# A change to a kernel

A Trainium2 kernel in Tile. Each change is traced through the code before it is run; then its result is given, and at the end why.

## The inputs

From the reference program:

~~~python
D_MODEL = 1024
BATCH = 1
SEQ = 128
DEPTH = 2
DEC_BATCH = 1
DEC_SEQ = 512
PAST_LEN = 128
GRID_W = 64
ATTN_BLOCK = 128
WINDOW = 128
SGU_CHUNK = 128
RET_CHUNK = 128
HEAD_DIM = 64
GROUP_WIDTH = D_MODEL // 4
A_HEADS = GROUP_WIDTH // HEAD_DIM
A_KV_HEADS = A_HEADS // 2
A_GROUP = A_HEADS // A_KV_HEADS
B_HEADS = 4
B_HEAD_DIM = GROUP_WIDTH // B_HEADS
C_HEADS = 4
C_HEAD_DIM = GROUP_WIDTH // C_HEADS
D_GROUPS = 4
D_GROUP_DIM = GROUP_WIDTH // D_GROUPS
POOL_WINDOWS = (2, 4, 8, 16)
D_FF = 2816
CONV_W = 3
ROPE_BASE = 10000.0
LN_EPS = 1e-5
NEG_INF = -1e30
SPLIT_SIZES = (GROUP_WIDTH, A_KV_HEADS * HEAD_DIM, A_KV_HEADS * HEAD_DIM,
               GROUP_WIDTH, GROUP_WIDTH,
               GROUP_WIDTH, GROUP_WIDTH, GROUP_WIDTH, GROUP_WIDTH, GROUP_WIDTH,
               GROUP_WIDTH)
IN_WIDTH = sum(SPLIT_SIZES)
kernel_name = "hybrid_prefix_diffusion_step"
F32 = jnp.float32
_first_inputs = setup_inputs
_narrow_inputs = setup_inputs
~~~

The reference program's inputs, by name, type and shape:

~~~text
x_prompt: float32 [1, 128, 1024]
x_sample: float32 [1, 512, 1024]
cache_attn_k: float32 [1, 2, 128, 2, 64]
cache_attn_v: float32 [1, 2, 128, 2, 64]
state_ret: float32 [1, 2, 2, 4, 64, 64]
c: float32 [1, 1024]
c_ctx: float32 [1024]
w_ada: float32 [2, 1024, 6144]
b_ada: float32 [2, 6144]
w_in: float32 [2, 1024, 2560]
w_out: float32 [2, 1024, 1024]
attn_sink: float32 [2, 4]
sgu_norm_w: float32 [2, 256]
sgu_norm_b: float32 [2, 256]
sgu_ws: float32 [2, 4, 128, 128]
sgu_bs: float32 [2, 4, 128]
ret_decay: float32 [2, 2, 4]
ret_gn_w: float32 [2, 2, 256]
pool_w: float32 [2, 4, 64, 64]
pool_scale: float32 [2, 256]
ffn_up: float32 [2, 1024, 5632]
ffn_conv_w: float32 [2, 3, 5632]
ffn_conv_b: float32 [2, 5632]
ffn_down: float32 [2, 2816, 1024]
ln_w: float32 [2, 2, 1024]
ln_b: float32 [2, 2, 1024]
~~~

## The kernel

This version passes the check below. Parts that the changes do not touch are left out, as marked.

~~~python
import math
from contextlib import ExitStack
import concourse.bass as bass
import concourse.tile as tile
from concourse import mybir
from concourse._compat import with_exitstack
F32 = mybir.dt.float32
F32R = mybir.dt.float32r
AF = mybir.ActivationFunctionType
ALU = mybir.AluOpType
AX = mybir.AxisListType
P = 128
D = 1024
KD = D // P
DEPTH = 2
NLAT = 512
DFF = 2816
KF = DFF // P
HD = 64
EPS = 1e-5
ALPHA = (2.0 * DEPTH) ** 0.25
SPLITS = (256, 128, 128, 256, 256, 256, 256, 256, 256, 256, 256)
OFFS = [sum(SPLITS[:i]) for i in range(len(SPLITS))]
O_QA, O_KA, O_VA, O_UB, O_VB, O_QC, O_KC, O_VC, O_GF, O_GB, O_PD = OFFS
POOL_WINDOWS = (2, 4, 8, 16)
W = 642
NT = 5
SPLIT_COL = 386
UW = 664
C_ID, C_BD, C_MASK, C_RELF, C_TRIF, C_RELB, C_TRIB = 0, 128, 256, 768, 896, 1024, 1152
C_IQ, C_KC, C_COS, C_SIN, C_PF = 1280, 1536, 1538, 2050, 2562
C_N = 2594
def tcol(t):
    return 0 if t == 0 else 130 + (t - 1) * P
def cond_of(t):
    return 0 if t == 0 else 1
def make_consts():
    import numpy as np
    f32 = np.float32
    c = np.zeros((P, C_N), f32)
    i = np.arange(P)
    c[:, C_ID:C_ID + P] = np.eye(P, dtype=f32)
    c[:, C_BD:C_BD + P] = np.where(i[:, None] // HD == i[None, :] // HD, f32(1.0 / HD), f32(0))
    c[:, C_MASK:C_MASK + P] = np.where(i[None, :] >= i[:, None], f32(0), f32(-1e30))
    c[:, C_MASK + 3 * P:C_MASK + 4 * P] = np.where(i[None, :] <= i[:, None], f32(0), f32(-1e30))
    rel = (i[None, :] - i[:, None]).astype(f32)
    c[:, C_RELF:C_RELF + P] = np.maximum(rel, 0)
    c[:, C_TRIF:C_TRIF + P] = np.where(rel >= 0, f32(0.125), f32(0))
    c[:, C_RELB:C_RELB + P] = np.maximum(-rel, 0)
    c[:, C_TRIB:C_TRIB + P] = np.where(rel <= 0, f32(0.125), f32(0))
    c[:, C_IQ:C_IQ + P] = (i + 1).astype(f32)[None, :]
    c[:, C_IQ + P:C_IQ + 2 * P] = (P - i).astype(f32)[None, :]
    c[:, C_KC] = (P - 1 - i).astype(f32)
    c[:, C_KC + 1] = i.astype(f32)
    half = HD // 2
    freqs = (f32(10000.0) ** (-np.arange(0, half, 2, dtype=f32) / f32(half))).astype(f32)
    t = np.arange(NLAT)
    for p in range(P):
        d = p % HD
        pos = (t // 64 if d < half else t % 64).astype(f32)
        ang = (pos * freqs[d % 16]).astype(f32)
        c[p, C_COS:C_COS + NLAT] = np.cos(ang).astype(f32)
        s = np.sin(ang).astype(f32)
        c[p, C_SIN:C_SIN + NLAT] = -s if (d % half) < 16 else s
    for g, win in enumerate(POOL_WINDOWS):
        n = P
        tt = np.arange(n)
        cnt = np.minimum(tt + win // 2, n) - np.maximum(tt - win // 2, 0)
        fac = (f32(win) / cnt.astype(f32)).astype(f32)
        rows = slice((g % 2) * HD, (g % 2) * HD + HD)
        b = C_PF + (g // 2) * 16
        c[rows, b:b + 8] = fac[:8][None, :]
        c[rows, b + 8:b + 16] = fac[-8:][None, :]
    return c
@with_exitstack
def kernel_body(
    ctx, tc, x_prompt, x_sample, cache_k, cache_v, state_ret, c_lat, c_ctx,
    w_ada, b_ada, w_in, w_out, attn_sink, sgu_nw, sgu_nb, sgu_ws, sgu_bs, ret_decay, ret_gn_w,
    pool_w, pool_scale, ffn_up, ffn_conv_w, ffn_conv_b, ffn_down, ln_w, ln_b, consts,
    y_prompt, y_sample, new_k, new_v, new_s,
):
    nc = tc.nc
    V, S, G, T = nc.vector, nc.scalar, nc.gpsimd, nc.tensor
    load, side = nc.sync.dma_start, nc.scalar.dma_start
    NW, NU = 12, 24
    one = ctx.enter_context(tc.tile_pool(name="one", bufs=1))
    par = ctx.enter_context(tc.tile_pool(name="par", bufs=2))
    stg = ctx.enter_context(tc.tile_pool(name="stg", bufs=2))
    wp = ctx.enter_context(tc.tile_pool(name="wp", bufs=NW))
    up = ctx.enter_context(tc.tile_pool(name="up", bufs=NU))
    sm = ctx.enter_context(tc.tile_pool(name="sm", bufs=8))
    pp = ctx.enter_context(tc.tile_pool(name="pp", bufs=8, space=bass.MemoryType.PSUM))
    drm = ctx.enter_context(tc.tile_pool(name="drm", bufs=2, space=bass.MemoryType.DRAM))
    cnt = [0]
    def nm(p):
        cnt[0] += 1
        return f"{p}{cnt[0]}"
    def unit(shape, name="u"):
        u = up.tile([P, UW], F32, tag="u", name=nm(name))[:, 0:math.prod(shape[1:])]
        if len(shape) == 3:
            u = u.rearrange("p (a b) -> p a b", b=shape[2])
        elif len(shape) == 4:
            u = u.rearrange("p (a b c) -> p a b c", b=shape[2], c=shape[3])
        return u
    def small(n, name="s"):
        return sm.tile([P, n], F32, tag=f"s{n}", name=nm(name))
    def bank(n=512, name="m"):
        return pp.tile([P, 512], F32, tag="m", name=nm(name))[:, 0:n]
    ident = one.tile([P, P], F32, name="ident")
    bd = one.tile([P, P], F32, name="bd")
    epsb = one.tile([P, 1], F32, name="epsb")
    mhalf = one.tile([P, 4], F32, name="mhalf")
    zero = one.tile([P, 2 * KD], F32, name="zero")
    hh = one.tile([P, KD, W], F32R, name="hh")
    hl = one.tile([P, KD, W], F32R, name="hl")
    y8 = one.tile([P, KD, W], F32, name="y8")
    cs = one.tile([P, KD, 2], F32, name="cs")
    scT = one.tile([P, KD, 32], F32, name="scT")
    hhf = hh.bitcast(F32)
    side(out=cs[:, :, 0], in_=c_ctx.rearrange("(p k) -> p k", k=KD))
    side(out=cs[:, :, 1], in_=c_lat[0].rearrange("(p k) -> p k", k=KD))
    side(out=ident, in_=consts[:, C_ID:C_ID + P])
    V.memset(scT, 0.0)
    V.memset(epsb, EPS)
    V.memset(mhalf, -0.5)
    V.memset(zero, 0.0)
    S.activation(out=scT[:, :, 0:2], in_=cs, func=AF.Silu)
    for h in (hh, hl):
        V.tensor_copy(out=h[:, :, 128:130], in_=zero.rearrange("p (k c) -> p k c", c=2))
    class Cols:
        n = 2
        def __init__(self, src, c0, regroup=False):
            self.src, self.c0, self.regroup = src, c0, regroup
        def dma(self):
            self.st = stg.tile([P, KD, 256], F32, tag="st", name=nm("st"))
            load(out=self.st, in_=self.src[:, self.c0:self.c0 + 256].rearrange("(k p) c -> p k c", p=P))
        def view(self, u):
            if self.regroup:
                v = self.st.rearrange("p k (kv g d) -> p k kv g d", kv=2, g=2)[:, :, :, u, :]
                return v, (KD, P), lambda w: w.rearrange("p k (kv d) -> p k kv d", kv=2)
            return self.st[:, :, u * P:(u + 1) * P], (KD, P), None
    class Vals(Cols):
        def view(self, u):
            return self.st[:, 4 * u:4 * u + 4, :], (4, 256), None
    class Rows:
        def __init__(self, chunks):
            self.chunks, self.n = chunks, len(chunks) // 2
        def dma(self):
            self.st = stg.tile([P, 4, 512], F32, tag="st", name=nm("st"))
            for j, pieces in enumerate(self.chunks):
                for p0, p1, ap in pieces:
                    load(out=self.st[p0:p1, j, :], in_=ap)
        def view(self, u):
            return self.st[:, 2 * u:2 * u + 2, :], (2, 512), None
    class AdaStage:
        n = 0
        def __init__(self, l, b, k):
            self.l, self.b, self.k = l, b, k
        def dma(self):
            self.st = stg.tile([P, 4, 512], F32, tag="st", name=nm("st"))
            wv = w_ada[self.l].rearrange("(p k) (j n) -> k p j n", k=KD, n=512)
            load(out=self.st, in_=wv[self.k][:, 4 * self.b:4 * self.b + 4, :])
    def split(view, shape, sub, eng):
        wh = wp.tile([P] + list(shape), F32R, tag="w", name=nm("wh"))
        wl = wp.tile([P] + list(shape), F32R, tag="w", name=nm("wl"))
        oh, of, ol = wh, wh.bitcast(F32), wl
        if sub is not None:
            oh, of, ol = sub(oh), sub(of), sub(ol)
        S.activation(out=oh, in_=view, func=AF.Copy)
        eng.tensor_tensor(out=ol, in0=view, in1=of, op=ALU.subtract)
        return wh, wl
    class Stream:
        NB = 2
        def __init__(self):
            self.stages, self.i_dma, self.i_split, self.u_split = [], 0, 0, 0
            self.ready, self.live, self.ada = [], 0, {}
            self.pool_share = 0
        def add(self, *st):
            self.stages += st
        def start(self):
            while self.i_dma < min(self.NB, len(self.stages)):
                self.stages[self.i_dma].dma()
                self.i_dma += 1
        def _done(self):
            if self.i_dma < len(self.stages):
                self.stages[self.i_dma].dma()
                self.i_dma += 1
        def advance(self, limit=99):
            while self.i_split < len(self.stages) and limit > 0:
                st = self.stages[self.i_split]
                if self.i_split >= self.i_dma:
                    break
                if isinstance(st, AdaStage):
                    ada_step(st)
                    self.i_split += 1
                    self._done()
                    limit -= 1
                    continue
                if self.live >= NW // 2:
                    break
                self.cnt = getattr(self, "cnt", 0) + 1
                eng = G if self.pool_share and self.cnt % self.pool_share == 0 else V
                self.ready.append(split(*st.view(self.u_split), eng))
                self.live += 1
                limit -= 1
                self.u_split += 1
                if self.u_split == st.n:
                    self.i_split += 1
                    self.u_split = 0
                    self._done()
        def take(self):
            if not self.ready:
                self.advance()
            return self.ready.pop(0)
        def free(self, n=1, limit=99):
            self.live -= n
            self.advance(limit)
    ws = Stream()
    class Ada:
        pass
    adas = {}
    def ada_new(l):
        a = Ada()
        a.modT = par.tile([P, 4, KD, 2], F32, tag="modT", name=nm("modT"))
        a.scratch = drm.tile([2, 2, D], F32, tag="gs", name=nm("gs"))
        adas[l] = a
    def ada_step(st):
        l, b, k = st.l, st.b, st.k
        if l not in adas:
            ada_new(l)
        a = adas[l]
        if k == 0:
            a.row = unit([P, 512], name="row")
            G.memset(a.row, 0.0)
            src = b_ada[l, 2048 * b:2048 * (b + 1)].rearrange("(j n) -> j n", n=512)
            for j in range(4):
                side(out=a.row[32 * j:32 * j + 2, :], in_=src[j].partition_broadcast(2))
            a.ps = bank(name="ada")
        for j in range(4):
            T.matmul(a.ps[32 * j:32 * j + 32, :], scT[:, k, :], st.st[:, j, :],
                     start=(k == 0), stop=(k == KD - 1), tile_position=(0, 32 * j))
        if k == KD - 1:
            V.tensor_tensor(out=a.row, in0=a.ps, in1=a.row, op=ALU.add)
            pending.append(lambda: ada_finish(a, b))
    pending = []
    def flush():
        while pending:
            pending.pop(0)()
    def ada_finish(a, b):
        for gate, j0 in {0: [], 1: [(0, 0)], 2: [(1, 2)]}[b]:
            for jj in range(2):
                j = j0 + jj
                side(out=a.scratch[gate, :, jj * 512:(jj + 1) * 512], in_=a.row[32 * j:32 * j + 2, :])
        pt = bank(name="adaT")
        ptv = pt.rearrange("p (q j c) -> p q j c", q=4, j=4)
        for q in range(4):
            T.transpose(pt[:, q * P:(q + 1) * P], a.row[:, q * P:(q + 1) * P], ident)
        for j0, s in {0: [(0, 0), (2, 1)], 1: [(2, 2)], 2: [(0, 3)]}[b]:
            for jj in range(2):
                V.tensor_copy(out=a.modT[:, s, 4 * jj:4 * jj + 4, :], in_=ptv[:, :, j0 + jj, 0:2])
    def gate_tiles(a, gate, h):
        out = []
        for cnd in range(2):
            g = unit([P, 512], name="gate")
            side(out=g, in_=a.scratch[gate, cnd, h * 512:(h + 1) * 512].partition_broadcast(P))
            out.append(g)
        return out
    def params(l):
        rows = unit([P, P], name="prow")
        side(out=rows[0:16, :], in_=ln_w[l].rearrange("a (m p) -> (a m) p", p=P))
        side(out=rows[16:32, :], in_=ln_b[l].rearrange("a (m p) -> (a m) p", p=P))
        side(out=rows[32:34, :], in_=pool_scale[l].rearrange("(m p) -> m p", p=P))
        side(out=rows[34:38, :], in_=ret_gn_w[l].rearrange("a (m p) -> (a m) p", p=P))
        cr = unit([P, 2, P], name="crow")
        side(out=cr[0:88, 0, :], in_=ffn_conv_w[l, 0:2].rearrange("t (f p) -> (t f) p", p=P))
        side(out=cr[0:44, 1, :], in_=ffn_conv_w[l, 2].rearrange("(f p) -> f p", p=P))
        side(out=cr[44:88, 1, :], in_=ffn_conv_b[l].rearrange("(f p) -> f p", p=P))
        pt = bank(name="prT")
        T.transpose(pt[:, 0:38], rows[0:38, :], ident[0:38, 0:38])
        T.transpose(pt[:, 128:216], cr[0:88, 0, :], ident[0:88, 0:88])
        T.transpose(pt[:, 256:344], cr[0:88, 1, :], ident[0:88, 0:88])
        prm = par.tile([P, 38], F32, tag="prm", name=nm("prm"))
        cwT = par.tile([P, 4, 44], F32, tag="cwT", name=nm("cwT"))
        V.tensor_copy(out=prm, in_=pt[:, 0:38])
        V.tensor_copy(out=cwT[:, 0:2, :], in_=pt[:, 128:216].rearrange("p (t f) -> p t f", t=2))
        V.tensor_copy(out=cwT[:, 2:4, :], in_=pt[:, 256:344].rearrange("p (t f) -> p t f", t=2))
        return prm, cwT
    def mods(a, prm_ln, which):
        sh, sc = a.modT[:, 2 * which], a.modT[:, 2 * which + 1]
        s = par.tile([P, KD, 2], F32, tag=f"ms{which}", name=nm("ms"))
        V.tensor_scalar(out=s, in0=sc, scalar1=1.0, scalar2=None, op0=ALU.add)
        if prm_ln is None:
            return s, sh
        w, bb = prm_ln
        bcol = par.tile([P, KD, 2], F32, tag=f"mb{which}", name=nm("mb"))
        V.tensor_tensor(out=bcol, in0=s, in1=bb.unsqueeze(2).to_broadcast([P, KD, 2]), op=ALU.mult)
        V.tensor_tensor(out=bcol, in0=bcol, in1=sh, op=ALU.add)
        V.tensor_tensor(out=s, in0=s, in1=w.unsqueeze(2).to_broadcast([P, KD, 2]), op=ALU.mult)
        return s, bcol
    def rstd_of(var, name="rs"):
        v = small(1, name + "v")
        V.tensor_scalar(out=v, in0=var, scalar1=EPS, scalar2=None, op0=ALU.add)
        r = small(1, name)
        G.tensor_tensor(out=r, in0=v, in1=mhalf[:, 0:1], op=ALU.pow)
        return r
    xs = {}
    res = {}
    stats = {}
    def load_res(src, h):
        for t in range(NT):
            x = unit([P, 512], name="xr")
            side(out=x, in_=src(t)[:, h * 512:(h + 1) * 512])
            xs[t, h] = x
    def resid(t, h, ps, gates, scaled):
        x = xs[t, h]
        tmp = unit([P, 512], name="rt")
        V.tensor_tensor(out=tmp, in0=ps, in1=gates[cond_of(t)], op=ALU.mult)
        if scaled:
            G.tensor_tensor(out=x, in0=x, in1=tmp, op=ALU.add)
        else:
            V.scalar_tensor_tensor(out=x, in0=x, scalar=ALPHA, in1=tmp, op0=ALU.mult, op1=ALU.add)
        if h == 0:
            stats[t] = sm.tile([P, 2, 6], F32, tag="bn", name=nm("bn"))
        V.bn_stats(out=stats[t][:, h, :], in_=x)
    def norm(t):
        mv = small(2, "mv")
        V.bn_aggr(out=mv, in_=stats[t])
        r = rstd_of(mv[:, 1:2])
        nb = small(1, "nb")
        V.scalar_tensor_tensor(out=nb, in0=mv[:, 0:1], scalar=-1.0, in1=r, op0=ALU.mult, op1=ALU.mult)
        S.activation(out=xs[t, 0], in_=xs[t, 0], func=AF.Identity, scale=r, bias=nb)
        V.tensor_scalar(out=xs[t, 1], in0=xs[t, 1], scalar1=mv[:, 0:1], scalar2=r,
                        op0=ALU.subtract, op1=ALU.mult)
    def ln_bcast(l, i, alpha):
        out = []
        for src in (ln_w, ln_b):
            hs = []
            for h in range(2):
                u = unit([P, 512], name="lnb")
                side(out=u, in_=src[l, i, h * 512:(h + 1) * 512].partition_broadcast(P))
                if alpha:
                    G.tensor_scalar(out=u, in0=u, scalar1=ALPHA, scalar2=None, op0=ALU.mult)
                hs.append(u)
            out.append(hs)
        return out
    def affine(t, lnwb, dst, engs):
        lw, lb = lnwb
        for h in range(2):
            x = xs.pop((t, h))
            engs[h].tensor_tensor(out=x, in0=x, in1=lw[h], op=ALU.mult)
            engs[h].tensor_tensor(out=x, in0=x, in1=lb[h], op=ALU.add)
            side(out=dst(t)[:, h * 512:(h + 1) * 512], in_=x)
    def to_h(t, sb):
        s, b = sb
        c = cond_of(t)
        c0 = tcol(t)
        pts = []
        for half in range(2):
            pt = bank(name="hT")
            for q in range(4):
                T.transpose(pt[:, q * P:(q + 1) * P], xs[t, half][:, q * P:(q + 1) * P], ident)
            pts.append(pt)
        for half in range(2):
# ... lines 364 to 368 left out
            ks = slice(4 * half, 4 * half + 4)
            S.activation(out=hh[:, ks, c0:c0 + P], in_=h32, func=AF.Copy)
            V.tensor_tensor(out=hl[:, ks, c0:c0 + P], in0=h32, in1=hhf[:, ks, c0:c0 + P], op=ALU.subtract)
    GA, GB = (0, SPLIT_COL), (SPLIT_COL, W)
    def fm_mm(u, lo, hi):
        wh, wl = u
        ps = bank(hi - lo, name="fm")
        for k in range(KD):
            T.matmul(ps, wh[:, k, :], hh[:, k, lo:hi], start=(k == 0), stop=False)
            T.matmul(ps, wl[:, k, :], hh[:, k, lo:hi], start=False, stop=False)
            T.matmul(ps, wh[:, k, :], hl[:, k, lo:hi], start=False, stop=(k == KD - 1))
        return ps
    class Mix:
        pass
    def attn_setup(m, l):
        m.mask = unit([P, 512], name="mask")
        side(out=m.mask, in_=consts[:, C_MASK:C_MASK + 512])
        m.cos = unit([P, 512], name="cos")
        side(out=m.cos, in_=consts[:, C_COS:C_COS + 512])
        m.sin = unit([P, 512], name="sin")
        side(out=m.sin, in_=consts[:, C_SIN:C_SIN + 512])
        m.sink = par.tile([P, 4], F32, tag="sink", name=nm("sink"))
        side(out=m.sink, in_=attn_sink[l].partition_broadcast(P))
        ckv = unit([P, 3, P], name="ckv")
        side(out=ckv[:, 0, :], in_=cache_k[0, l].rearrange("s k d -> s (k d)"))
        side(out=ckv[:, 1, :], in_=cache_v[0, l].rearrange("s k d -> s (k d)"))
        m.ck, m.cv, m.ckT = ckv[:, 0, :], ckv[:, 1, :], ckv[:, 2, :]
    def attn_setup2(m):
        pt = bank(P, name="ckT")
        T.transpose(pt, m.ck, ident)
        V.tensor_copy(out=m.ckT, in_=pt)
    def ret_setup(m, l):
        rt = unit([P, 512], name="reltri")
        side(out=rt, in_=consts[:, C_RELF:C_RELF + 512])
        iq = unit([P, 258], name="iq")
        side(out=iq, in_=consts[:, C_IQ:C_IQ + 258])
        dec = par.tile([P, 8], F32, tag="dec", name=nm("dec"))
        side(out=dec, in_=ret_decay[l].rearrange("a h -> (a h)").partition_broadcast(P))
        s0s = []
        for d in range(2):
            s0 = sm.tile([P, 2, HD], F32, tag="S", name=nm("S"), bufs=10)
# ... lines 410 to 412 left out
        ab = small(8, "ab")
        V.tensor_scalar(out=ab, in0=dec, scalar1=-1.0, scalar2=None, op0=ALU.mult)
        V.tensor_tensor(out=ab, in0=ab, in1=dec, op=ALU.min)
        tt = small(8, "tt")
        S.activation(out=tt, in_=ab, func=AF.Exp)
        yield
        q = small(8, "q")
        V.tensor_scalar(out=q, in0=tt, scalar1=2.0, scalar2=None, op0=ALU.add)
        V.reciprocal(out=q, in_=q)
        V.tensor_tensor(out=q, in0=q, in1=tt, op=ALU.mult)
        z = small(8, "z")
        V.tensor_tensor(out=z, in0=q, in1=q, op=ALU.mult)
        acc = small(8, "acc")
        V.tensor_scalar(out=acc, in0=z, scalar1=1.0 / 17, scalar2=1.0 / 15, op0=ALU.mult, op1=ALU.add)
        for n in (13, 11, 9, 7, 5, 3, 1):
            V.tensor_tensor(out=acc, in0=acc, in1=z, op=ALU.mult)
            V.tensor_scalar(out=acc, in0=acc, scalar1=1.0 / n, scalar2=None, op0=ALU.add)
        V.scalar_tensor_tensor(out=acc, in0=acc, scalar=2.0, in1=q, op0=ALU.mult, op1=ALU.mult)
        lgb = par.tile([P, 8], F32, tag="lgb", name=nm("lgb"))
        V.tensor_scalar(out=lgb, in0=dec, scalar1=0.0, scalar2=None, op0=ALU.min)
        V.tensor_tensor(out=lgb, in0=lgb, in1=acc, op=ALU.subtract)
        lgp = par.tile([P, 4], F32, tag="lgp", name=nm("lgp"))
        lv = lgb.rearrange("p (m a) -> p m a", a=2)
        V.tensor_copy(out=lgp[0:64, :], in_=lv[0:64, :, 0])
        V.tensor_copy(out=lgp[64:128, :], in_=lv[64:128, :, 1])
        m.st = [{}, {}]
        for d in range(2):
            s0 = s0s[d]
            sums = small(2, "ssum")
            V.tensor_reduce(out=sums, in_=s0, axis=AX.X, op=ALU.add)
            V.tensor_scalar(out=sums, in0=sums, scalar1=1.0 / HD, scalar2=None, op0=ALU.mult)
            V.tensor_tensor(out=s0, in0=s0, in1=sums.unsqueeze(2).to_broadcast([P, 2, HD]), op=ALU.subtract)
            m.st[d][1 if d == 0 else 4] = s0
        yield
        m.D = []
        for d in range(2):
            Dt = unit([P, 4, P], name="Dt")
            for h in range(4):
                S.activation(out=Dt[:, h, :], in_=rt[:, d * 256:d * 256 + P], func=AF.Exp,
                             scale=lgb[:, d * 4 + h:d * 4 + h + 1])
            G.tensor_tensor(out=Dt, in0=Dt,
                            in1=rt[:, d * 256 + P:d * 256 + 2 * P].unsqueeze(1).to_broadcast([P, 4, P]),
# ... lines 455 to 462 left out
        m.cd = par.tile([P, 4], F32, tag="cd", name=nm("cd"))
        S.activation(out=m.cd, in_=lgp, func=AF.Exp, scale=float(P))
        m.kd = par.tile([P, 8], F32, tag="kd", name=nm("kd"))
# ... lines 466 to 468 left out
        V.tensor_scalar(out=m.kd, in0=m.kd, scalar1=0.125, scalar2=None, op0=ALU.mult)
    def sgu_setup(m, l):
        w = unit([P, 4, P], name="ws")
        side(out=w, in_=sgu_ws[l].rearrange("h i j -> i h j"))
# ... lines 473 to 476 left out
        side(out=m.nwb[:, 0, :], in_=sgu_nw[l].partition_broadcast(P))
        side(out=m.nwb[:, 1, :], in_=sgu_nb[l].partition_broadcast(P))
# ... lines 479 to 483 left out
        S.activation(out=m.wsT, in_=pt.rearrange("p (h i) -> p h i", h=4), func=AF.Copy)
    def pool_setup(m, l):
        m.pw = par.tile([P, 2, HD], F32, tag="pw", name=nm("pw"))
        side(out=m.pw, in_=pool_w[l].rearrange("(t a) c d -> (a c) t d", a=2))
        m.pf = par.tile([P, 2, 2, 8], F32, tag="pf", name=nm("pf"))
        side(out=m.pf, in_=consts[:, C_PF:C_PF + 32].rearrange("p (t e c) -> p t e c", t=2, e=2))
    SWAP = [(i + 16) % 32 for i in range(32)]
    def rope(m, raw):
        sw = unit([P, NLAT], name="sw")
        V.stream_shuffle(out=sw, in_=raw[:, 130:W], mask=SWAP)
        V.tensor_tensor(out=sw, in0=sw, in1=m.sin, op=ALU.mult)
        G.tensor_tensor(out=raw[:, 130:W], in0=raw[:, 130:W], in1=m.cos, op=ALU.mult)
        V.tensor_tensor(out=raw[:, 130:W], in0=raw[:, 130:W], in1=sw, op=ALU.add)
# ... lines 497 to 504 left out
        side(out=new_v[0, l].rearrange("s k d -> s (k d)"), in_=m.v[:, 0, :])
# ... lines 506 to 508 left out
        S.activation(out=ko, in_=pt, func=AF.Copy)
        side(out=new_k[0, l].rearrange("s k d -> s (k d)"), in_=ko)
    def attn_block(m, t):
# ... lines 512 to 545 left out
        V.scalar_tensor_tensor(out=nm4, in0=mx, scalar=0.125, in1=m.sink, op0=ALU.mult, op1=ALU.max)
        es = small(4, "es")
        V.tensor_tensor(out=es, in0=m.sink, in1=nm4, op=ALU.subtract)
        V.tensor_scalar(out=nm4, in0=nm4, scalar1=-1.0, scalar2=None, op0=ALU.mult)
        yield
        S.activation(out=es, in_=es, func=AF.Exp)
# ... lines 552 to 555 left out
        V.tensor_tensor(out=sums, in0=sums, in1=es, op=ALU.add)
        V.reciprocal(out=sums, in_=sums)
# ... lines 558 to 560 left out
        for kv in range(2):
            yield
            for b0 in range(0, nb, 2):
# ... lines 564 to 569 left out
                PT = unit([P, len(bs_) * 256], name="PTs")
# ... lines 571 to 584 left out
        S.activation(out=y8[:, 0:2, c0:c0 + P], in_=po.rearrange("p (g q) -> p g q", g=2), func=AF.Copy)
    def tm_mm(t, units):
        ps = bank(256, name="tm")
        c0 = tcol(t)
        for k in range(KD):
            wh, wl = units[k // 4]
            T.matmul(ps, hh[:, k, c0:c0 + P], wh[:, k % 4, :], start=(k == 0), stop=False)
            T.matmul(ps, hh[:, k, c0:c0 + P], wl[:, k % 4, :], start=False, stop=False)
            T.matmul(ps, hl[:, k, c0:c0 + P], wh[:, k % 4, :], start=False, stop=(k == KD - 1))
        return ps
    def vb_out(m, t, ps):
        bn = sm.tile([P, 6], F32, tag="bn1", name=nm("bn1"))
        V.bn_stats(out=bn, in_=ps)
        mv = small(2, "mv")
        V.bn_aggr(out=mv, in_=bn)
# ... lines 600 to 603 left out
        V.tensor_scalar(out=v, in0=ps, scalar1=mv[:, 0:1], scalar2=r, op0=ALU.subtract, op1=ALU.mult)
        G.tensor_tensor(out=v, in0=v, in1=m.nwb[:, 0, :], op=ALU.mult)
        G.tensor_tensor(out=v, in0=v, in1=m.nwb[:, 1, :], op=ALU.add)
# ... lines 607 to 619 left out
        V.tensor_reduce(out=sums, in_=pv, axis=AX.X, op=ALU.add)
        V.tensor_scalar(out=sums, in0=sums, scalar1=1.0 / HD, scalar2=None, op0=ALU.mult)
        V.tensor_tensor(out=v.rearrange("p (h e) -> p h e", h=4), in0=pv,
                        in1=sums.unsqueeze(2).to_broadcast([P, 4, HD]), op=ALU.subtract)
# ... lines 624 to 637 left out
    def sgu_gate(p, ps, lo, hi):
        for a, b in ((lo, min(hi, P)), (max(lo, 130), hi)):
            if a < b:
                V.tensor_tensor(out=y8[:, 2 + p, a:b], in0=ps[:, a - lo:b - lo], in1=y8[:, 2 + p, a:b], op=ALU.mult)
    def ret_step(m, d, t, kv):
        s1 = sm.tile([P, 2, HD], F32, tag="S", name=nm("S"), bufs=10)
        for p in range(2):
            V.scalar_tensor_tensor(out=s1[:, p, :], in0=m.st[d][t][:, p, :],
                                   scalar=m.cd[:, d * 2 + p:d * 2 + p + 1],
                                   in1=kv[:, p, :], op0=ALU.mult, op1=ALU.add)
        return s1
    def ret_states(m, l):
        kvp = {}
        prev = None
        def products(t, kt, dirs):
# ... lines 653 to 671 left out
            elif t > 1:
                kk = sm.tile([P, 2, HD], F32, tag="S", name=nm("KV"), bufs=10)
# ... lines 674 to 731 left out
        S.activation(out=sq, in_=po, func=AF.Square)
        on = unit([P, 2, 2, P], name="on")
        S.activation(out=on, in_=po.rearrange("p (m d i) -> p m d i", m=2, d=2), func=AF.Copy)
# ... lines 735 to 738 left out
        S.activation(out=rs, in_=pv, func=AF.Sqrt, bias=epsb)
        V.reciprocal(out=rs, in_=rs)
        V.tensor_tensor(out=on, in0=on, in1=rs.rearrange("p (m d i) -> p m d i", m=2, d=2), op=ALU.mult)
# ... lines 742 to 746 left out
    def pool_in(ps_a, ps_b):
        x = unit([P, 664], name="px")
        for a, b in ((0, 8), (136, 144), (656, 664)):
            G.memset(x[:, a:b], 0.0)
        S.activation(out=x[:, 8:136], in_=ps_a[:, 0:P], func=AF.Copy)
        S.activation(out=x[:, 144:400], in_=ps_a[:, 130:386], func=AF.Copy)
        S.activation(out=x[:, 400:656], in_=ps_b, func=AF.Copy)
        return x
    def pool_mix(m, prm, pt, x):
        n = 664
        lo, hi = 1, n
        s = unit([P, n], name="p2")
        G.tensor_tensor(out=s[:, 1:n], in0=x[:, 0:n - 1], in1=x[:, 1:n], op=ALU.add)
# ... lines 760 to 791 left out
    def lane(*gens):
        lanes.append(list(gens))
    def tick():
        flush()
        for ln in list(lanes):
# ... lines 797 to 805 left out
            if not ln:
                lanes.remove(ln)
    def mixers(l, m, prm):
        attn_setup(m, l)
        pool_setup(m, l)
# ... lines 811 to 813 left out
        for i in range(4):
            us.append(ws.take())
            ps = fm_mm(us[i], *GA)
            S.activation(out=raws[i][:, 0:SPLIT_COL], in_=ps, func=AF.Copy)
            yield "start"
        attn_setup2(m)
        lane(ret_setup(m, l))
        for i in range(4):
            ps = fm_mm(us[i], *GB)
            S.activation(out=raws[i][:, SPLIT_COL:W], in_=ps, func=AF.Copy)
            if i < 3:
                rope(m, raws[i])
# ... lines 826 to 828 left out
        def keep(o):
            u = ws.take()
            ps = fm_mm(u, *GA)
            S.activation(out=o[:, 0:SPLIT_COL], in_=ps, func=AF.Copy)
            tick()
            ps = fm_mm(u, *GB)
            V.tensor_copy(out=o[:, SPLIT_COL:W], in_=ps)
            ws.free()
            tick()
            return o
        def vals(fn):
            u2 = [ws.take(), ws.take()]
            for t in range(NT):
                fn(m, t, tm_mm(t, u2))
                if t == NT - 1:
                    ws.free(2)
                tick()
        m.kc = [y8[:, 6, :], y8[:, 7, :]]
        u = ws.take()
        ps = fm_mm(u, *GA)
        S.activation(out=m.kc[0][:, 0:SPLIT_COL], in_=ps, func=AF.Copy)
        attn_values(m, raws[3], l)
        lane(attn_block(m, 1), attn_block(m, 3), attn_block(m, 0))
        tick()
        ps = fm_mm(u, *GB)
        V.tensor_copy(out=m.kc[0][:, SPLIT_COL:W], in_=ps)
        ws.free()
        tick()
        u = ws.take()
        ps = fm_mm(u, *GA)
        S.activation(out=m.kc[1][:, 0:SPLIT_COL], in_=ps, func=AF.Copy)
        tick()
        lane(attn_block(m, 2), attn_block(m, 4))
        ps = fm_mm(u, *GB)
        V.tensor_copy(out=m.kc[1][:, SPLIT_COL:W], in_=ps)
        ws.free()
        tick()
# ... lines 866 to 871 left out
        for d in range(2):
            for p in range(2):
                g = y8[:, 4 + p, :] if d == 0 else unit([P, W], name="g")
                u = ws.take()
                for lo, hi in (GA, GB):
                    ps = fm_mm(u, lo, hi)
                    S.activation(out=g[:, lo:hi], in_=ps, func=AF.Silu)
                    if hi == W:
                        G.tensor_scalar(out=g, in0=g, scalar1=prm[:, 34 + d * 2 + p:35 + d * 2 + p], scalar2=None,
                                        op0=ALU.mult)
                        ws.free()
# ... lines 883 to 886 left out
        for i in range(2):
# ... lines 888 to 893 left out
            if i == 0:
                lane(ret_out(m, 1), ret_out(m, 3))
            lane(pool_mix(m, prm, i, x))
            tick()
        vals(vb_out)
# ... lines 899 to 904 left out
        for p in range(2):
# ... lines 906 to 908 left out
            tick()
        while lanes:
            tick()
    def conv_a(cwT, f, ps):
        n = SPLIT_COL
        o = unit([P, W], name="cv")
        S.activation(out=o[:, 0:n], in_=ps, func=AF.Identity, scale=cwT[:, 1, f:f + 1], bias=cwT[:, 3, f:f + 1])
        V.scalar_tensor_tensor(out=o[:, 1:n], in0=ps[:, 0:n - 1], scalar=cwT[:, 0, f:f + 1], in1=o[:, 1:n],
                               op0=ALU.mult, op1=ALU.add)
        V.scalar_tensor_tensor(out=o[:, 0:n - 1], in0=ps[:, 1:n], scalar=cwT[:, 2, f:f + 1], in1=o[:, 0:n - 1],
                               op0=ALU.mult, op1=ALU.add)
        bnd = small(1, "bnd")
        V.tensor_scalar(out=bnd, in0=ps[:, n - 1:n], scalar1=cwT[:, 0, f:f + 1], scalar2=cwT[:, 3, f:f + 1],
                        op0=ALU.mult, op1=ALU.add)
        return o, bnd
    def conv_b(cwT, f, ps, o, bnd):
        n = W - SPLIT_COL
        ob = o[:, SPLIT_COL:W]
        S.activation(out=ob[:, 1:n], in_=ps[:, 1:n], func=AF.Identity, scale=cwT[:, 1, f:f + 1], bias=cwT[:, 3, f:f + 1])
        V.scalar_tensor_tensor(out=ob[:, 0:1], in0=ps[:, 0:1], scalar=cwT[:, 1, f:f + 1], in1=bnd,
                               op0=ALU.mult, op1=ALU.add)
        V.scalar_tensor_tensor(out=ob[:, 1:n], in0=ps[:, 0:n - 1], scalar=cwT[:, 0, f:f + 1], in1=ob[:, 1:n],
                               op0=ALU.mult, op1=ALU.add)
        V.scalar_tensor_tensor(out=o[:, SPLIT_COL - 1:W - 1], in0=ps, scalar=cwT[:, 2, f:f + 1],
                               in1=o[:, SPLIT_COL - 1:W - 1], op0=ALU.mult, op1=ALU.add)
    def wout_chunk(l, k, h):
        c = slice(h * 512, h * 512 + 512)
        if k >= 2:
            return [(0, P, w_out[l, k * P:(k + 1) * P, c])]
        return [(kv * HD, kv * HD + HD, w_out[l, kv * P + k * HD:kv * P + (k + 1) * HD, c]) for kv in range(2)]
    for k in range(KD):
        ws.add(AdaStage(0, 0, k))
    for l in range(DEPTH):
        win = w_in[l]
        fill = [AdaStage(0, b, k) for b in (1, 2) for k in range(KD)] if l == 0 else []
        for st in (Cols(win, O_QA, True), Cols(win, O_KA), Cols(win, O_KC), Vals(win, O_VC), Cols(win, O_QC),
                   Cols(win, O_GF), Cols(win, O_GB), Cols(win, O_PD), Vals(win, O_VB), Cols(win, O_UB)):
            ws.add(st)
            if st.src is win and st.c0 != O_QA:
                ws.add(*fill[:2])
                fill = fill[2:]
        for h in range(2):
            for k0 in (0, 4):
                ws.add(Rows([wout_chunk(l, k, h) for k in range(k0, k0 + 4)]))
        fill = [AdaStage(l + 1, b, k) for b in range(3) for k in range(KD)] if l + 1 < DEPTH else []
        for fp in range(KF // 2):
            ws.add(Cols(ffn_up[l], fp * 256), *fill[:1])
            ws.add(Cols(ffn_up[l], DFF + fp * 256), *fill[1:2 if fp else 3])
            fill = fill[2 if fp else 3:]
        ws.add(*fill)
        for h in range(2):
            for k0 in range(0, KF, 4):
                ws.add(Rows([[(0, P, ffn_down[l, k * P:(k + 1) * P, h * 512:h * 512 + 512])]
                             for k in range(k0, min(k0 + 4, KF))]))
    def x_in(t):
        return x_prompt[0] if t == 0 else x_sample[0, (t - 1) * P:t * P, :]
    def y_out(t):
        return y_prompt[0] if t == 0 else y_sample[0, (t - 1) * P:t * P, :]
    ws.start()
    load_res(x_in, 0)
    load_res(x_in, 1)
    prm, cwT = params(0)
    for t in range(NT):
        ws.advance(1)
        for h in range(2):
            pt = bank(name="xT")
            for q in range(4):
                T.transpose(pt[:, q * P:(q + 1) * P], xs[t, h][:, q * P:(q + 1) * P], ident)
            dst = y8[:, 4 * h:4 * h + 4, tcol(t):tcol(t) + P]
            if h == 0:
                V.tensor_copy(out=dst, in_=pt.rearrange("p (q c) -> p q c", q=4))
            else:
                S.activation(out=dst, in_=pt.rearrange("p (q c) -> p q c", q=4), func=AF.Copy)
    ws.advance(KD - NT)
    flush()
    sb = mods(adas[0], None, 0)
    for k in range(KD):
        for c, a, b in ((0, 0, P), (1, 130, W)):
            V.tensor_scalar(out=y8[:, k, a:b], in0=y8[:, k, a:b], scalar1=sb[0][:, k, c:c + 1],
                            scalar2=sb[1][:, k, c:c + 1], op0=ALU.mult, op1=ALU.add)
            S.activation(out=hh[:, k, a:b], in_=y8[:, k, a:b], func=AF.Copy)
            V.tensor_tensor(out=hl[:, k, a:b], in0=y8[:, k, a:b], in1=hhf[:, k, a:b], op=ALU.subtract)
    ws.advance()
    side(out=bd, in_=consts[:, C_BD:C_BD + P])
    late = []
    for l in range(DEPTH):
        m = Mix()
        step = 0
        for _ in mixers(l, m, prm):
            if late and step < 1:
                late.pop(0)()
            step += 1
        sf = mods(adas[l], (prm[:, 0:8], prm[:, 16:24]), 1)
        xd = drm.tile([NT, P, D], F32, tag="xd", name=nm("xd"))
        src = x_in if l == 0 else (lambda t, x=xd_prev: x[t])
        gates = gate_tiles(adas[l], 0, 0)
        load_res(src, 0)
        for h in range(2):
            if h == 1:
                gates = gate_tiles(adas[l], 0, 1)
                load_res(src, 1)
                lnb = ln_bcast(l, 0, True)
            us = [ws.take() for _ in range(4)]
            for i, t in enumerate(range(NT)):
                c0 = tcol(t)
                if h == 0:
                    for tt in ([0, 1] if t == 0 else [t + 1] if t + 1 < NT else []):
                        c1 = tcol(tt)
                        S.activation(out=hh[:, :, c1:c1 + P], in_=y8[:, :, c1:c1 + P], func=AF.Copy)
                        V.tensor_tensor(out=hl[:, :, c1:c1 + P], in0=y8[:, :, c1:c1 + P], in1=hhf[:, :, c1:c1 + P],
                                        op=ALU.subtract)
                ps = bank(name="wo")
                for k in range(KD):
                    wh, wl = us[k // 2]
                    T.matmul(ps, hh[:, k, c0:c0 + P], wh[:, k % 2, :], start=(k == 0), stop=False)
                    T.matmul(ps, hh[:, k, c0:c0 + P], wl[:, k % 2, :], start=False, stop=False)
                    T.matmul(ps, hl[:, k, c0:c0 + P], wh[:, k % 2, :], start=False, stop=(k == KD - 1))
                    if t == NT - 1 and k % 2 == 1:
                        ws.free()
                if h == 1 and t > 0:
                    to_h(t - 1, sf)
                    affine(t - 1, lnb, lambda t_: xd[t_], (G, G))
                resid(t, h, ps, gates, l > 0)
                if h == 1:
                    norm(t)
        late.append(lambda: (to_h(NT - 1, sf), affine(NT - 1, lnb, lambda t_: xd[t_], (G, G))))
        LAG = 2
        act, outs, queue = [], {}, []
# ... lines 1037 to 1040 left out
        def finish_b(item):
            (br, f), u, o, bnd = item
            ps = fm_mm(u, *GB)
            conv_b(cwT, br * KF + f, ps, o, bnd)
            outs[br, f] = o
            if br == 1:
                a, g = outs.pop((0, f)), outs.pop((1, f))
                S.activation(out=a, in_=a, func=AF.Silu)
                dst = y8[:, f - KF + KD, :] if f >= KF - KD else unit([P, W], name="act")
                G.tensor_tensor(out=dst, in0=a, in1=g, op=ALU.mult)
                act.append(dst)
            ws.free()
            flush()
        for i, (br, f) in enumerate(order):
            u = ws.take()
            ps = fm_mm(u, *GA)
            if i == 0:
                late.pop(0)()
            o, bnd = conv_a(cwT, br * KF + f, ps)
            queue.append(((br, f), u, o, bnd))
            if len(queue) > LAG:
                finish_b(queue.pop(0))
        while queue:
            finish_b(queue.pop(0))
        nxt = l + 1 < DEPTH
        gates = gate_tiles(adas[l], 1, 0)
        load_res(lambda t: xd[t], 0)
        if nxt:
            prm2, cwT2 = params(l + 1)
            sb = mods(adas[l + 1], (prm[:, 8:16], prm[:, 24:32]), 0)
        xd_prev = drm.tile([NT, P, D], F32, tag="xd", name=nm("xd"))
        def act_split(k, a, b):
            S.activation(out=hh[:, k % KD, a:b], in_=act[k][:, a:b], func=AF.Copy)
            V.tensor_tensor(out=hl[:, k % KD, a:b], in0=act[k][:, a:b], in1=hhf[:, k % KD, a:b], op=ALU.subtract)
        TAIL = 8
        steps = [(h, k) for h in range(2) for k in range(KF)]
        def prep(i):
            if i < len(steps):
                k = steps[i][1]
                act_split(k, 0, P)
                act_split(k, 130, W)
        AHEAD = 2
# ... lines 1083 to 1086 left out
        def dmm(ps, t, k):
            c0 = tcol(t)
            wh, wl = us[k // 2]
            s_ = k % KD
            T.matmul(ps, hh[:, s_, c0:c0 + P], wh[:, k % 2, :], start=(k == 0), stop=False)
            T.matmul(ps, hh[:, s_, c0:c0 + P], wl[:, k % 2, :], start=False, stop=False)
            T.matmul(ps, hl[:, s_, c0:c0 + P], wh[:, k % 2, :], start=False, stop=(k == KF - 1))
        for h in range(2):
            pss = [bank(name="dn") for _ in range(NT)]
            us = {}
            cut = KF if h == 0 else KF - TAIL
            for k in range(KF):
                if k % 2 == 0:
                    us[k // 2] = ws.take()
                if k >= cut:
                    continue
                for t in range(NT):
                    dmm(pss[t], t, k)
                if k % 2 == 1:
                    ws.free()
                if done < len(steps):
                    prep(done)
                    done += 1
                if h == 1 and k == 9:
                    gates = gate_tiles(adas[l], 1, 1)
                    load_res(lambda t, x=xd: x[t], 1)
                if h == 1 and k == 11:
                    lnb = ln_bcast(l, 1, nxt)
            while h == 1 and done < len(steps):
                prep(done)
                done += 1
            if h == 0:
                for t in range(NT):
                    resid(t, 0, pss[t], gates, True)
                continue
            for t in range(NT):
                for k in range(cut, KF):
                    dmm(pss[t], t, k)
                    if t == NT - 1 and k % 2 == 1:
                        ws.free()
                if nxt and t > 0:
                    to_h(t - 1, sb)
                    affine(t - 1, lnb, lambda t_, x=xd_prev: x[t_], (G, G))
                resid(t, 1, pss[t], gates, True)
                norm(t)
                if not nxt:
                    affine(t, lnb, y_out, (G, V))
        if nxt:
            late.append(lambda x=xd_prev: (to_h(NT - 1, sb), affine(NT - 1, lnb, lambda t_: x[t_], (G, G))))
            prm, cwT = prm2, cwT2
_INS = ['x_prompt', 'x_sample', 'cache_attn_k', 'cache_attn_v', 'state_ret', 'c', 'c_ctx',
        'w_ada', 'b_ada', 'w_in', 'w_out', 'attn_sink', 'sgu_norm_w', 'sgu_norm_b', 'sgu_ws', 'sgu_bs',
        'ret_decay', 'ret_gn_w', 'pool_w', 'pool_scale', 'ffn_up', 'ffn_conv_w', 'ffn_conv_b', 'ffn_down',
        'ln_w', 'ln_b']
_OUTS = [(1, P, D), (1, NLAT, D), (1, DEPTH, P, 2, HD), (1, DEPTH, P, 2, HD), (1, DEPTH, 2, 4, HD, HD)]
def kernel(**inputs):
# ... lines 1143 to 1150 left out
    for name, a in feeds:
        a = _np.ascontiguousarray(a)
        arrays[f"in_{name}_dram"] = a
        args.append(nc.dram_tensor(f"in_{name}_dram", a.shape, _mybir.dt.from_np(a.dtype), kind="ExternalInput").ap())
    for i, shape in enumerate(_OUTS):
        args.append(nc.dram_tensor(f"out_{i}_dram", shape, F32, kind="ExternalOutput").ap())
# ... lines 1157 to 1161 left out
~~~

## The check

Each version is built for the chip and then run in the instruction-level simulator with its race detector on. The run must end, and the outputs must be finite and agree with the reference within bounds. A version can fail by a data race, a semaphore race, a deadlock, NaN or inf, wrong values, a read of memory that it has not written, or a refusal by the build. The simulator fills memory that was never written with NaN and refuses most reads of bytes that still belong to an earlier tile. Tile gives a tile its slot at its first write; tiles of one tag take their slots in the order in which the code first writes them, while other ready work may be reordered; a deadlock over slots is found when the kernel is built. The race detector takes semaphore waits and drains, with what follows from them, as order. Queue order serves between TensorE's matmuls and transposes, except in the row-tile case below; on another engine it does not order a compute instruction's write after an earlier compute instruction's read, whatever the distance. It also counts as data races, when nothing orders them, two engines on one PSUM bank and 32-partition quadrant, reads included; two matmuls from different row tiles of one tiling mode into one bank and quadrant; and two Pool instructions in which different Q7 cores both read or both write the same 16 partitions, the cores being counted from each operand's start partition. A wait on an engine's compute instruction covers its earlier compute instructions. Most reads of SBUF or PSUM bytes last written under another tensor's name are refused, padding included.

## Change 1, to the kernel above

~~~diff
--- before.py
+++ after.py
@@ -82,7 +82,7 @@
     nc = tc.nc
     V, S, G, T = nc.vector, nc.scalar, nc.gpsimd, nc.tensor
     load, side = nc.sync.dma_start, nc.scalar.dma_start
-    NW, NU = 12, 24
+    NW, NU = 12, 21
     one = ctx.enter_context(tc.tile_pool(name="one", bufs=1))
     par = ctx.enter_context(tc.tile_pool(name="par", bufs=2))
     stg = ctx.enter_context(tc.tile_pool(name="stg", bufs=2))
~~~

### Trace

1. The diff has one hunk. `NW, NU = 12, 24` becomes `NW, NU = 12, 21`. `NW` keeps 12, so `wp` and the test `self.live >= NW // 2` are unaffected. `NU` is only the `bufs` of pool `up`, whose sole tag is `"u"`, each tile `[P, UW]` F32. No shape, PSUM bank, semaphore or index changes.

2. Space: 664 × 4 = 2656 bytes per partition per slot, and three slots are removed, so 7968 bytes per partition are released. Space cannot be the failure. The only question is whether code order ever needs more than 21 live unit tiles in a place where the next release depends on the tile that is waiting.

3. FFN gate, many long-lived units. `dst = y8[:, f - KF + KD, :] if f >= KF - KD else unit([P, W], name="act")`. With KF = 22 and KD = 8, f = 14..21 goes to y8 planes 0..7, and f = 0..13 each take a unit. At the end of the FFN up loop 14 act units therefore hold slots. The `order` list is partly left out, but `act[k]` is read for all k in 0..21, so each f must have been produced, and the count of 14 does not depend on the order.
   While the loop runs, pairs of `cv` tiles come on top: LAG = 2 queued, one being made, and those waiting in `outs`. The exact peak depends on the omitted order, so nothing is concluded here. These tiles are released after the final multiply.

4. When is an act unit released? `steps = [(h, k) for h in range(2) for k in range(KF)]` has 44 entries, and `prep(i)` calls `act_split` on `act[k]`. Each act unit is thus read twice: steps k and 22 + k. The one with k = 0 has its last read at step 22, k = 13 at step 35. None is free before step 22.

5. Can step 22 run before the down matmuls? It writes `hh[:, 0, ...]`, as k % KD = 0. Steps 0, 8 and 16 write the same plane, and `dmm` must read each, through `hh[:, s_, c0:c0 + P]`, before it is replaced. The initial prep loop is among the left-out lines, but more than eight early preps would replace planes that `dmm` has still to read. So the second read of an act unit lies behind h = 0 matmuls into the `dn` banks, k = 16 or its equivalent among them.

6. Layer 0, code order after the FFN loop, with `finish_b` drained:
   - 14 act units are held.
   - `gates = gate_tiles(adas[l], 1, 0)` writes 2 units: total 16. They are read only in `resid`, after the `dn` sums.
   - `load_res(lambda t: xd[t], 0)` writes 5 units: total 21. They are held through `resid`, and on through `norm` and `affine`.
   - `nxt` is true, so `params(l + 1)` writes `rows` (22nd) and `cr` (23rd).

   With 24 slots, 23 fit, which agrees with the passing version. With 21, `rows` has no slot at its first write, `side(out=rows[0:16, :], in_=ln_w[l]...)`.

7. Can something else free a slot for `rows`? Temporaries from the FFN (`cv`, and `row` of the ada steps once `ada_finish` has read it) can drain, but they are not among the 21 counted. Gates and xr tiles wait for `resid(t, 0, pss[t], gates, True)`; act units wait for step 22. All 21 holders need `dn` matmuls.

8. Could the scheduler run the `dn` matmuls ahead of `params`? `params` takes `pt = bank(name="prT")`, tag `"m"`, first written by `T.transpose(pt[:, 0:38], rows[0:38, :], ...)`, which needs `rows` loaded. The `dn` tiles, `pss = [bank(name="dn") for _ in range(NT)]`, have the same tag and are first written later in code. Tiles of one tag get first writes in code order, so no `dn` bank is written before `prT`. The cycle closes: `rows` waits for an act, gate or xr slot; each waits for `dn`; `dn` waits behind `prT`; `prT` waits for `rows`. Eight PSUM banks do not help, since order, not count, blocks.

9. Layer 1 skips `params`: 14 + 2 + 5 = 21 just fits. `rt` in `resid` is a 22nd, but the `prep(done)` calls of h = 0 reach step 22 if at least one prep was made beforehand, freeing `act[0]`. That place is not the problem on the printed lines. The mixers' peaks lie partly in omitted lines and are not judged; a shortage there would show the same kind of failure.

10. Weighing: no data access or arithmetic changes, so races and wrong values have no source. The slot cycle in layer 0's down projection holds on every schedule that keeps the tag order, and it is found when the kernel is built. The forecast is a deadlock.

Verdict before the run: it deadlocks (chance of passing: 3 in 100).

### Result

The version deadlocked.

~~~text
DeadlockException: Deadlock detected!
Tile st905_6531 (needed by I-6532, InstDMACopy from kernel.py::152) is waiting for a slot of tag 'st' of pool 'stg' (bufs=2); all of that tag's slots are held by st873_6319, st880_6394.
Tile prow888_6413 (needed by I-6414, InstDMACopy from kernel.py::270) is waiting for a slot of tag 'u' of pool 'up' (bufs=21); all of that tag's slots are held by act578_3561, act585_3628, act608_3839, act615_3906, act641_4134, act648_4201, act671_4412, act678_4479, act701_4690, act708_4757, act731_4968, act738_5035, act764_5263, act771_5330, gate881_6399, gate882_6401, xr883_6403, xr884_6405, xr885_6407, xr886_6409, xr887_6411.
If the tiles on a line above must be live at the same time, raise bufs= for their tag or give some of them another tag.
  line 1157, in kernel: with _tile.TileContext(nc) as tc, tc.manual_schedule():
~~~

## Trying a fix

Steps 6 to 8 found it: `prow888_6413` is the 22nd tile of tag `'u'`; the 21 holders are 14 `act`, `gate881` and `gate882`, and `xr883` to `xr887`. `params` must run before `gates` and `load_res`. The `st905_6531` line follows from this block.

~~~diff
--- before.py
+++ after.py
@@ -1064,9 +1064,9 @@
             finish_b(queue.pop(0))
         nxt = l + 1 < DEPTH
-        gates = gate_tiles(adas[l], 1, 0)
-        load_res(lambda t: xd[t], 0)
         if nxt:
             prm2, cwT2 = params(l + 1)
             sb = mods(adas[l + 1], (prm[:, 8:16], prm[:, 24:32]), 0)
+        gates = gate_tiles(adas[l], 1, 0)
+        load_res(lambda t: xd[t], 0)
         xd_prev = drm.tile([NT, P, D], F32, tag="xd", name=nm("xd"))
         def act_split(k, a, b):
~~~

With 14 `act` units held, `rows` and `cr` make 16, and only their loads and the `prT` transposes free them. Gates and `xr` then reach 21. The later `rt` gets the slot of `act[0]` at step 22, inside h = 0, because `dmm` for k = 0 needs one earlier prep. Layer 1 closes the same way. The remaining risk is a peak in left-out mixer lines of layer 1; layer 0 passed those lines. Chance of passing: 88 in 100.

The patched version passed the check.

The run confirms that the reordered block builds and passes with 21 slots in both layers; the patched version was not run on a chip. It cures the fault and keeps `NU` at 21. In exchange, the last two `xr` loads may have to wait for `rows` and `cr` to be freed. The cause says "must run before `gates` and `load_res`", but between them the count is 14 + 2 + 2 = 18, which also fits.

## Why change 1 failed

The deciding rule is that tiles of one tag are first written in code order, which comes from the stated terms of the check. A wait for a slot is safe only where some holder can be released without work that is itself behind the waiting tile. Before the change, 24 slots covered the demand of 23 in layer 0, so no unit tile had to wait at this place for one of the 21 long-lived holders.

On a chip. The build stops while the instructions are being ordered, so no program exists and nothing reaches a chip.

The trace in hindsight. The forecast was right. Step 6 decided it by the count, and steps 7 and 8 close the cycle; all three hold. Steps 3 and 5 touched the omitted `order` and initial prep lines without resting on them. Step 9 made layer 1 conditional on an early prep: `dmm` for k = 0 reads `hh` plane 0, so one prep comes first. The patched version, which passed, settles that layer 1 and the mixers build at 21 slots. The trace did not foresee the second waiting line, for tag `st`; that line went away with `stg` still at `bufs=2`.

To carry over. When a change lowers `bufs` of a shared tag or adds live tiles to it, count the tiles live wherever a new one is first written, including short-lived ones such as `prow` and `crow`. Then check whether any holder can be released without work that the waiting tile itself holds up, through a second tag's write order for instance. Where none can, taking the short-lived tiles before the long-lived ones may lower the peak.
